# A change to a kernel

A Trainium2 kernel in raw Bass. Each change is traced through the code before it is run; then its result is given, and at the end why.

## The inputs

From the reference program:

~~~python
D_MODEL = 1024
BATCH = 1
SEQ = 1024
DEPTH = 1
DEC_BATCH = 8
DEC_SEQ = 4
PAST_LEN = 2048
PAGE_SIZE = 128
ATT_WIDTH = D_MODEL // 2
CONV_WIDTH = D_MODEL - ATT_WIDTH
DIFF_HEAD_DIM = 64
ATT_V_DIM = 2 * DIFF_HEAD_DIM
N_ATT_HEADS = ATT_WIDTH // ATT_V_DIM
IN_COLS = 3 * ATT_WIDTH + 2 * CONV_WIDTH
CONV_K = 31
N_BUCKETS = 32
MAX_DISTANCE = 128
N_MEM = 256
N_X_HEADS = 4
X_HEAD_DIM = D_MODEL // N_X_HEADS
D_FF = ((8 * D_MODEL + 3 * 256 - 1) // (3 * 256)) * 256
Q_BLOCK = 128
RMS_EPS = 1e-6
LN_EPS = 1e-5
ATT_SCALE = DIFF_HEAD_DIM ** -0.5
X_SCALE = X_HEAD_DIM ** -0.5
kernel_name = "hymba_diffattn_conformer_step"
~~~

The reference program's inputs, by name, type and shape:

~~~text
x_prompt: float32 [1, 1024, 1024]
x_sample: float32 [8, 4, 1024]
mem_prompt: float32 [1, 256, 1024]
cache_k: float32 [1, 160, 128, 4, 128]
cache_v: float32 [1, 160, 128, 4, 128]
state_conv: float32 [1, 8, 30, 512]
cache_mem_k: float32 [1, 8, 256, 4, 256]
cache_mem_v: float32 [1, 8, 256, 4, 256]
page_table: int32 [8, 16]
rel_bias_table: float32 [32, 4]
norm_mix_pre: float32 [1, 1024]
norm_mix_post: float32 [1, 1024]
w_in: float32 [1, 1024, 2560]
lambda_q1: float32 [1, 64]
lambda_k1: float32 [1, 64]
lambda_q2: float32 [1, 64]
lambda_k2: float32 [1, 64]
subln_g: float32 [1, 128]
dw_w: float32 [1, 31, 512]
dw_b: float32 [1, 512]
conv_ln_g: float32 [1, 512]
conv_ln_b: float32 [1, 512]
beta_att: float32 [1, 512]
beta_conv: float32 [1, 512]
w_out: float32 [1, 1024, 1024]
norm_x_pre: float32 [1, 1024]
norm_x_post: float32 [1, 1024]
w_xq: float32 [1, 1024, 1024]
w_xk: float32 [1, 1024, 1024]
w_xv: float32 [1, 1024, 1024]
w_xo: float32 [1, 1024, 1024]
norm_ffn_pre: float32 [1, 1024]
norm_ffn_post: float32 [1, 1024]
w_gate: float32 [1, 1024, 2816]
w_up: float32 [1, 1024, 2816]
w_down: float32 [1, 2816, 1024]
~~~

## The kernel

This version passes the check below. Parts that the changes do not touch are left out, as marked.

~~~python
import math
from contextlib import ExitStack
import numpy as np
import concourse.bass as bass
from concourse import mybir
F32 = mybir.dt.float32
F32R = mybir.dt.float32r
I32 = mybir.dt.int32
ALU = mybir.AluOpType
ACT = mybir.ActivationFunctionType
AX = mybir.AxisListType
ds = bass.ds
P = 128
D = 1024
TP = 1024
DB, DS = 8, 4
TS = DB * DS
T = TP + TS
KT = D // P
CHUNK = T // 3
NH = 4
CT = 4
CK = 31
PAGES = 16
NBUCKET = 32
NMEM = 256
DFF = 2816
QT = TP // P
ROWS = 8
SC = DB * NH * ROWS
SCALE = 64 ** -0.5
XSCALE = 256 ** -0.5
LAM_INIT = 0.8 - 0.6 * math.exp(0.0)
RMS_EPS, LN_EPS = 1e-6, 1e-5
MASKED = -1e30
GROUPS = [8, 8, 6]
PHASES = [("in", 10), ("out", 4), ("mem", 8), ("xq", 4), ("xo", 4),
# ... lines 38 to 43 left out
TILE0 = {k: 2 * v for k, v in PAIR0.items()}
ALL_TILES = 2 * _n
VROW = {"mix_pre": 0, "mix_post": 8, "x_pre": 16, "x_post": 24, "ffn_pre": 32, "ffn_post": 40,
        "subln": 48, "dw_b": 49, "ln_g": 53, "ln_b": 57, "b_att": 61, "b_conv": 65}
NVEC = 69
# ... lines 49 to 67 left out
def hymba_step(nc, io):
    ctx = ExitStack()
    with ctx:
        def sem(name):
            return ctx.enter_context(nc.semaphore(name))
        base = (nc.sbuf_base + 31) // 32 * 32
        XB = KT * T * 4
        R1, R2A, R2B, R3 = base, base + 2 * XB, base + 3 * XB, base + 4 * XB
        RW = R3 + XB
        RC = RW + 32768
        TB4 = T * 4
        def at(name, shape, dt, off):
            return nc.alloc_sbuf_tensor_at(name, shape, dt, offset=off)
        XH = at("XH", [P, KT, T], F32R, R1)
        XL = at("XL", [P, KT, T], F32R, R1 + XB)
        H = at("H", [P, KT, T], F32, R2A)
        QK = at("QK", [P, KT, T], F32, R2A)
        Y = at("Y", [P, KT, T], F32, R3)
        HH = at("HH", [P, 8, T], F32R, R2A)
        HL = at("HL", [P, 8, T], F32R, R2B)
        RAW = [at(f"RAW{i}", [P, 8, 256], F32, RW + 8192 * i) for i in range(2)]
        WH = [at(f"WH{i}", [P, 8, P], F32R, RW + 16384 + 4096 * i) for i in range(2)]
        WL = [at(f"WL{i}", [P, 8, P], F32R, RW + 24576 + 4096 * i) for i in range(2)]
        IDENT = at("IDENT", [P, P], F32, RC)
        ONES = at("ONES", [P, P], F32, RC + 512)
        VECS = at("VECS", [P, 72], F32, RC + 1024)
        DW = at("DW", [P, 128], F32, RC + 1312)
        SMALL = at("SMALL", [P, 128], F32, RC + 1824)
        BIAST = at("BIAST", [P, NH, 256], F32, RC + 2336)
        TA = at("TA", [P, T], F32, RC + 2336)
        TB = at("TB", [P, T], F32, RC + 2336 + TB4)
        SB15 = at("SB15", [P, NH, 2, DS], F32, RC + 6432)
        NB = at("NB", [TS, DS, NH], F32, RC + 6560)
        KTOK = at("KTOK", [P, QT, P], F32, RC + 6656)
        SNEW = at("SNEW", [TS, SC], F32, RC + 6656)
        B4 = at("B4", [P, 4, NH * ROWS], F32, RC + 6656 + 1024)
        PM = at("PM", [P, SC], F32, RC + 6656 + 2048)
        QBS = at("QBS", [P, NH * (32 + ROWS)], F32, RC + 6656 + 3072)
        SNR = at("SNR", [P, 2, TS], F32, RC + 6656 + 3712)
        VROWS = at("VROWS", [NVEC, P], F32, R1)
        DWROWS = at("DWROWS", [CK * CT, P], F32, R1 + 512)
        LROWS = at("LROWS", [1, 4, 64], F32, R1 + 1024)
        TAB = at("TAB", [NBUCKET + 1, NH], F32, R1 + 2048)
        HOT = at("HOT", [NBUCKET + 1, 1024], F32, R1 + 2304)
        BVEC = at("BVEC", [NH, 384], F32, R1 + 6400)
        STATE = at("STATE", [120, 2, 512], F32, R1 + 8192)
        XIN = [at(f"XIN{i}", [P, D], F32, R3 + 4096 * i) for i in range(4)]
        XSIN = at("XSIN", [TS, D], F32, R3 + 16384)
        GP = at("GP", [P, CT, CK - 1 + TP], F32, R2B)
        GS = at("GS", [P, CT, DB, CK - 1 + DS], F32, R2B + 16864)
        ST = [at(f"ST{i}", [P, T], F32, R2B + 21216 + TB4 * i) for i in range(2)]
        KNEW = at("KNEW", [TS, 512], F32, R2B + 21216 + 2 * TB4)
        VNEW = at("VNEW", [TS, 512], F32, R2B + 21216 + 2 * TB4 + 2048)
        VTOK = at("VTOK", [P, QT, 512], F32, R3)
        CY = at("CY", [P, CT, T], F32, R3 + 16384)
        PT = at("PT", [P, P], I32, R2B + 21216 + 2 * TB4)[64:65, :]
        OTHER = at("OTHER", [TS, DB], F32, RC + 1824 + 352)
        VS = at("VS", [P, NH, TS], F32, R3 + 33280)
        OSB = at("OSB", [P, P], F32, R3 + 33280)
        PG = at("PG", [P, PAGES, 512], F32, R1)
        SD = at("SD", [P, 2, PAGES * P], F32, R1 + 32768)
        CNEW = at("CNEW", [P, CT, TS], F32, R1 + 36864)
        CTOK = at("CTOK", [TS, 2, 512], F32, R1 + 32768)
        KTS = [at(f"KTS{i}", [P, 512], F32, R1 + 49152 + 2048 * i) for i in range(2)]
        VST = [at(f"VST{i}", [P, 8, 32], F32, R1 + 49152 + 1024 * i) for i in range(2)]
        OB = at("OB", [P, 512], F32, R1 + 51200)
        PB = [at("PB0", [P, 2, TP], F32, R1 + 53248), at("PB1", [P, 2, TP], F32, R2B + 21216)]
        WT = at("WT", [P, QT, P], F32, R1 + 61440)
        QZ = at("QZ", [P, 2, P], F32, R1 + 65536)
        QB = at("QB", [P, DB, NH, ROWS], F32, R1 + 66560)
        def norm_scratch(tag, off, off2):
            t = [at(f"{tag}{i}", [P, T], F32, off + TB4 * i) for i in range(4)]
            u = [at(f"{tag}t{i}", [P, T], F32, off2 + TB4 * i) for i in range(2)]
            return t + u
        N0 = [None] + [at(f"N0{i}", [P, T], F32, R3 + 20480 + TB4 * i) for i in range(3)] \
            + [at(f"N0t{i}", [P, T], F32, R2B + 21216 + TB4 * i) for i in range(2)]
        NM = norm_scratch("NM", R2B + 16384, RC + 2336)
        MG = [at(f"MG{i}", [P, T], F32, R2B + 21216 + TB4 * i) for i in range(2)] \
            + [at(f"MGt{i}", [P, T], F32, RC + 2336 + TB4 * i) for i in range(2)]
        SEL = at("SEL", [P, NH, P], F32, R3)
        MRAW = at("MRAW", [P, 2, D], F32, R2B + 8192)
        KMT = at("KMT", [P, KT, NMEM], F32, R2B)
        VM = at("VM", [P, 2, D], F32, R2B + 8192)
        MH = at("MH", [P, KT, NMEM], F32R, R1)
        ML = at("ML", [P, KT, NMEM], F32R, R1 + 8192)
        VMT = at("VMT", [P, KT, NMEM], F32, R1 + 16384)
        KMTOK = at("KMTOK", [P, 2, D], F32, R1 + 24576)
        CKV = [at(f"CKV{i}", [P, 2, D], F32, R1 + 8192 * i) for i in range(2)]
        Q2S = [at(f"Q2S{i}", [P, KT, P], F32, R1 + 16384 + 4096 * i) for i in range(2)]
        XP = [at(f"XP{i}", [P, NH, NMEM], F32, R1 + 24576 + 4096 * i) for i in range(2)]
        XPT = [at(f"XPT{i}", [P, 8, P], F32, R1 + 32768 + 4096 * i) for i in range(2)]
        CKT = [at(f"CKT{i}", [P, 2, NMEM], F32, R1 + 40960 + 2048 * i) for i in range(2)]
        XS = at("XS", [P, NMEM], F32, R1 + 45056)
        OX = at("OX", [P, NMEM], F32, R1 + 46080)
        YZ = at("YZ", [P, KT, DB * (TS + DS)], F32, R1 + 49152)
        PTZ = at("PTZ", [P, 2, NH, DB * (TS + DS)], F32, R1 + 58368)
        HST = [at(f"HST{i}", [P, KT, P], F32, R1 + 4096 * i) for i in range(2)]
        OUTS = [at(f"OUTS{i}", [P, D], F32, R1 + 8192 + 4096 * i) for i in range(2)]
        PS = ctx.enter_context(nc.psum_tensor("PS", [P, 8, 512], F32))
        PSF = PS[:, :, :].rearrange("p b n -> p (b n)")
        hD = nc.dram_tensor("h_spill", (P, KT * T), F32, kind="Internal").ap()
        bD = nc.dram_tensor("bias_rows", (NH, P, 384), F32, kind="Internal").ap()
        EPS, LEPS = SMALL[:, 0:1], SMALL[:, 1:2]
        NLAM = SMALL[:, 2:3]
        LAMW = SMALL[0:1, 4:12]
        GATT = SMALL[:, 12:16]
# ... lines 174 to 177 left out
        RAT = [SMALL[:, 36 + i:37 + i] for i in range(2)]
        DMX, DMXN = SMALL[:, 40:42], SMALL[:, 42:44]
        DNM, DSUM, DSUMN, DRS = (SMALL[:, 80 + 2 * i:82 + 2 * i] for i in range(4))
        XMX = [SMALL[:, 44 + 4 * i:48 + 4 * i] for i in range(2)]
        XNM = [SMALL[:, 52 + 4 * i:56 + 4 * i] for i in range(2)]
        XSUM = [SMALL[:, 60 + 4 * i:64 + 4 * i] for i in range(2)]
        XRS = [SMALL[:, 68 + 4 * i:72 + 4 * i] for i in range(2)]
        XMXS, XNMS, XSUMS, XRSS = (SMALL[:, 76 + i:77 + i] for i in range(4))
        def vec(name, i=0):
            c = VROW[name] + i
            return VECS[:, c:c + 1]
        def bc3(ps_first):
            return PS[:, ps_first:ps_first + 3, 0:CHUNK]
        def slot(h, qb):
            return QT * h + QT - 1 - qb
        def groups(qb):
            return [(0, min(4, qb + 1))] + ([(4, qb + 1)] if qb >= 4 else [])
        def group0(h, qb):
            return 12 * h + (2 * (QT - 1 - qb) if qb >= 4 else 8 + 3 - qb)
        PAGE_BANK = [5, 5, 5, 4, 4, 4, 5, 5]
        def own_columns(ap):
            return ap.rearrange("p c (b w) -> p c b w", w=TS + DS)[:, :, :, 0:DS]
        def tok3(ap):
            return ap.rearrange("p (c n) -> p c n", c=3)
# ... lines 202 to 204 left out
        tile_done = sem("tile_done")
        psum_free = sem("psum_free")
        AHEAD_RAW, AHEAD = 4, 2
# ... lines 208 to 223 left out
        h_back = sem("h_back")
        def norm_sems(tag):
            steps = ([] if tag == "mix" else ["y_summed", "y_root", "y_scaled", "h_new", "h_new_v"]) \
                + ([] if tag == "end" else ["squared", "summed", "root", "scaled"])
            return {n: sem(f"{tag}_{n}") for n in steps}
        inverse = sem("inverse")
        n_mix, n_x, n_ffn, n_end = (norm_sems(tag) for tag in ("mix", "x", "ffn", "end"))
        in_hi = sem("in_hi")
        in_lo = sem("in_lo")
        IN = {"mix": 0, "out": KT, "x": 2 * KT, "xo": 3 * KT, "ffn": 4 * KT}
        OF = {"mix": n_mix, "x": n_x, "ffn": n_ffn}
# ... lines 235 to 286 left out
        YN = {"out": 0, "xo": KT, "d2": 2 * KT}
# ... lines 288 to 309 left out
        xsm_v = sem("xsm_v")
        xsm_a = sem("xsm_a")
        xsm_p = sem("xsm_p")
        hid_hi = sem("hid_hi")
        hid_lo = sem("hid_lo")
        e_staged = sem("e_staged")
        e_turned = sem("e_turned")
# ... lines 317 to 319 left out
        SET_BVEC, SET_ALL = 7, 12
        SM_NEG, SM_ALL = 9, 13
        SM_EXP, SM_TURNED = 4, 12
        DEC_ALL = 5
        MGP_VAR, MGP_HEAD, MGP_WIDE = 1, 1 + CT, 1 + CT + NH
        MGA_ROOT, MGA_HEAD, MGA_ROOTH = CT + 1, CT + 1, CT + NH + 2
        MGV_INV, MGV_INVH = CT + 1, 2 * CT + 2
        WIDE_BANK, WIDE_AFTER = (3, 0, 3, 3), (0, 0, 1, 3)
        XSM_ALL = 9
        STORED_MIXER, OUT_STORES = 6, 7
        @block.sync
        def _(sp):
            def pair_in(p, slot, halves, first=False):
                if not first:
                    sp.wait_ge(split_done, 2 * p - 2 + AHEAD_RAW)
                for dst, src in halves:
                    sp.dma_start(dst, src).then_inc(raw_landed[slot], 16)
            def columns(w, slot, col):
                rows = w.rearrange("(k p) n -> p k n", p=P)
                kt = w.shape[0] // P
                return [(RAW[slot][:, a:b, :], rows[:, a:b, ds(col, 256)])
                        for a, b in ((0, kt // 2), (kt // 2, kt))]
            def two(w, slot, col0, w1, col1):
                return [(RAW[slot][:, :, 128 * n:128 * n + 128],
                         x.rearrange("(k p) n -> p k n", p=P)[:, :, ds(c, 128)])
                        for n, (x, c) in enumerate(((w, col0), (w1, col1)))]
            def stream(w, name, col=0):
                with sp.Fori(0, PAIRS[name] // 2) as i:
                    for s in range(2):
                        pair_in(PAIR0[name] + 2 * i + s, s, columns(w, s, col + 512 * i + 256 * s))
# ... lines 350 to 353 left out
            GA, GG = 3 * 512, 4 * 512
# ... lines 355 to 370 left out
            def page_in(cache, b, j):
                page = sp.value_load(PT[:, ds(PAGES * b + j, 1)], min_val=0, max_val=n_pages - 1)
                src = cache[0].rearrange("n s h d -> n s (h d)")[ds(page, 1), :, :].rearrange("n s d -> (n s) d")
                sp.dma_start(PG[:, j, :], src).then_inc(pg_in[j], 16)
# ... lines 375 to 411 left out
            def store(dst, src, s=outs):
                pool.dma_start(dst, src).then_inc(s, 16)
# ... lines 414 to 473 left out
            def residual(norm, first=False):
                if first:
                    pool.wait_ge(h_back, 16)
                for k in range(0, KT, 2):
                    pool.wait_ge(norm["y_scaled"], k + 1)
                    pool.tensor_tensor(H[:, k, :], H[:, k, :], Y[:, k, :], ALU.add).then_inc(norm["h_new"], 1)
# ... lines 480 to 522 left out
        def _(act):
            def copy(dst, src, **kw):
                return act.activation(dst, src, ACT.Copy, **kw)
            def load(dst, src, s=rows_in):
                act.dma_start(dst, src).then_inc(s, 16)
# ... lines 528 to 552 left out
            copy(H[:, :, TP:T], PS[:, 0, 0:KT * TS].rearrange("p (k t) -> p k t", t=TS)).then_inc(x_taken_a, 1)
            def root(dst, src, s, width=D, eps=EPS):
                act.activation(dst, src, ACT.Sqrt, scale=1.0 / width, bias=eps).then_inc(s, 1)
            def pre_norm(norm, scratch, joined=True):
                r, sq, pr = scratch[1], scratch[2:4], scratch[4:6]
                for k in range(KT):
                    if joined:
                        act.wait_ge(norm["h_new" if k % 2 == 0 else "h_new_v"], k // 2 + 1)
                    if k >= 2:
                        act.wait_ge(norm["summed"], k - 1)
                    act.activation(sq[k % 2][:, :], H[:, k, :], ACT.Square).then_inc(norm["squared"], 1)
                act.wait_ge(norm["summed"], KT)
                root(tok3(r[:, :]), bc3(3), norm["root"])
                for k in range(KT):
                    act.wait_ge(norm["scaled"], k + 1)
                    copy(XH[:, k, :], pr[k % 2][:, :]).then_inc(in_hi, 1)
            def post_norm(norm, scratch):
                act.wait_ge(norm["y_summed"], 1)
                root(tok3(scratch[0][:, :]), bc3(0), norm["y_root"])
            act.wait_ge(x_taken_v, QT)
# ... lines 573 to 578 left out
            for c in range(CT):
                act.activation(CY[:, c, :], CY[:, c, :], ACT.Identity, bias=vec("dw_b", c)).then_inc(cy_ok, 1)
            t0 = TILE0["in"]
            with act.Fori(0, CT) as i:
                act.wait_ge(tile_done, t0 + 2 * i + 1 + AHEAD)
                act.wait_ge(glu_done, 2 * i)
                copy(tok3(ST[0][:, :]), bc3(0)).then_inc(psum_free, 1)
                act.wait_ge(tile_done, t0 + 2 * i + 2 + AHEAD)
                act.activation(tok3(ST[1][:, :]), bc3(3), ACT.Sigmoid).then_inc(psum_free, 1)
            act.wait_ge(glu_done, 2 * CT)
            act.wait_ge(h_spilled, 16)
            with act.Fori(0, NH // 2) as i:
                for s in range(2):
                    t = 8 + 2 * i + s
                    act.wait_ge(tile_done, t0 + t + 1 + AHEAD)
                    copy(tok3(ST[s][:, :]), bc3(3 * s)).then_inc(kv_staged, 1)
                    copy(tok3(QK[:, ds(2 * i + s, 1), :].rearrange("p a t -> p (a t)")), bc3(3 * s))\
                        .then_inc(psum_free, 1)
# ... lines 597 to 620 left out
            def att_exp(h, qb, m):
                r = qb % 2
                n = P * (qb + 1)
                act.wait_ge(negmax, slot(h, qb) + 1)
                act.activation(PB[r][:, m, 0:n], PSF[:, TP * m:TP * m + n], ACT.Exp, bias=NMX2[r][:, m:m + 1],
                               scale=SCALE, accum_out=SUM2[r][:, m:m + 1]).then_inc(p_done, 1)
            def att_take(h, qb):
                s = slot(h, qb)
                for g, (a, b) in enumerate(groups(qb)):
                    act.wait_ge(w_turned, group0(h, qb) + g + 1)
                    if g == 0:
                        act.wait_ge(pv_done, s)
                    copy(WT[:, a:b, :].rearrange("p a t -> p (a t)"), PS[:, 4, 0:P * (b - a)]).then_inc(wt_ok, 1)
                act.wait_ge(pv_done, s + 1)
                act.wait_ge(rsum, s + 1)
                act.wait_ge(o_turned, s)
                copy(OSB[:, :], PS[:, 5, 0:P], scale=RS2[qb % 2][:, 0:1]).then_inc(o_ok, 1)
            def half_pages(batch, half, a, b):
                for j in range(a, b):
                    act.wait_ge(k_turned, PAGES * batch + 8 * half + j + 1)
                    copy(KTS[j % 2][:, :], PS[:, 6 + j % 2, :]).then_inc(k_taken, 1)
# ... lines 642 to 693 left out
            def take_y(name):
                t1 = TILE0[name]
                with act.Fori(0, KT // 2) as i:
                    for s in range(2):
                        n = 2 * i + s
                        act.wait_ge(y_added, YN[name] + n)
                        act.wait_ge(tile_done, t1 + n + 1 + AHEAD)
                        act.activation(tok3(TA[:, :]), bc3(3 * s), ACT.Square).then_inc(y_squared, 1)
                        copy(tok3(Y[:, ds(n, 1), :].rearrange("p a t -> p (a t)")), bc3(3 * s)).then_inc(psum_free, 1)
            act.wait_ge(outs, 16 * STORED_MIXER)
            take_y("out")
# ... lines 705 to 709 left out
            def mem_tile(i, s, dst):
                act.wait_ge(tile_done, t1 + i + s + 1 + AHEAD)
                copy(dst, PS[:, 3 * s, 0:NMEM]).then_inc(psum_free, 1)
            for base_t, dst in ((0, KMT), (KT, VMT)):
                with act.Fori(0, KT // 2) as i:
# ... lines 715 to 719 left out
                copy(dst[:, n % 2, :].rearrange("p (a d) -> p a d", a=2), PS[:, 6:8, :]).then_inc(memkv_taken, 1)
            act.wait_ge(memkv_turned, 4)
            act.wait_ge(mem_k_out, 16)
            pre_norm(n_x, NM)
            t1 = TILE0["xq"]
            with act.Fori(0, KT // 2) as i:
                for s in range(2):
                    act.wait_ge(tile_done, t1 + 2 * i + s + 1 + AHEAD)
                    copy(tok3(Y[:, ds(2 * i + s, 1), :].rearrange("p a t -> p (a t)")), bc3(3 * s)).then_inc(psum_free, 1)
            act.wait_ge(psum_free, TILE0["xo"] + AHEAD)
            act.wait_ge(tile_done, TILE0["xo"] + AHEAD)
            act.wait_ge(mem_v_out, 16)
            def stage_query(q):
                copy(Q2S[q % 2][:, :, :], Y[:, :, P * q:P * q + P]).then_inc(q2_ok, 1)
# ... lines 734 to 758 left out
            for k in range(KT):
                act.wait_ge(xsm_v, XSM_ALL)
                act.wait_ge(x_out, QT)
                copy(XH[:, k, :], Y[:, k, :]).then_inc(in_hi, 1)
            take_y("xo")
            post_norm(n_ffn, NM)
            pre_norm(n_ffn, NM)
            done = 0
            for g, n in enumerate(GROUPS):
                t1 = TILE0[f"g{g}"]
                with act.Fori(0, n) as i:
                    act.wait_ge(tile_done, t1 + 2 * i + 1 + AHEAD)
                    act.wait_ge(psum_free, t1 + 2 * i + AHEAD)
                    act.activation(tok3(TA[:, :]), bc3(0), ACT.Silu).then_inc(psum_free, 1)
                    act.wait_ge(psum_free, t1 + 2 * i + 2 + AHEAD)
                    if g == 0:
                        act.wait_ge(h_spilled, 32)
                    copy(HH[:, ds(i, 1), :].rearrange("p a t -> p (a t)"), TB[:, :]).then_inc(hid_hi, 1)
                if g == 0:
                    t1 = TILE0["d0"]
                    with act.Fori(0, KT // 2) as i:
                        for s in range(2):
                            act.wait_ge(tile_done, t1 + 2 * i + s + 1 + AHEAD)
                            copy(tok3(Y[:, ds(2 * i + s, 1), :].rearrange("p a t -> p (a t)")), bc3(3 * s))\
                                .then_inc(psum_free, 1)
                if g == 2:
                    for n in range(KT):
                        act.wait_ge(psum_free, TILE0["d2"] + n + 1 + AHEAD)
                        act.wait_ge(y_added, YN["d2"] + n)
                        act.activation(TA[:, :], Y[:, n, :], ACT.Square).then_inc(y_squared, 1)
                done += n
            post_norm(n_end, NM)
            act.wait_ge(n_end["h_new"], KT // 2)
            act.wait_ge(n_end["h_new_v"], KT // 2)
            with act.Fori(0, QT // 2) as i:
                for s in range(2):
# ... lines 795 to 797 left out
        def _(dve):
            def split_at(t_base, i4, v):
                slot = (v // 2) % 2
                t = t_base + 4 * i4 + v
                raw = RAW[slot][:, :, P * (v % 2):P * (v % 2) + P]
                dve.wait_ge(raw_landed[slot], 32 * (t_base // 4 + v // 4 + 1) + 32 * i4)
                dve.wait_ge(tile_done, t + 1)
                dve.tensor_copy(WH[v % 2][:, :, :], raw).then_inc(hi_done, 1)
                dve.wait_ge(hi_done, t + 1)
                dve.tensor_tensor(WL[v % 2][:, :, :], raw, WH[v % 2][:, :, :].bitcast(F32), ALU.subtract)\
                    .then_inc(split_done, 1)
# ... lines 809 to 836 left out
            with dve.Fori(0, 2) as i:
                for j in range(4):
                    dve.wait_ge(x_turned, 4 * i + j + 1)
                    dve.tensor_copy(H[:, 4:8, ds(512 * i + P * j, P)],
                                    PS[:, 2 * j + 1, :].rearrange("p (k t) -> p k t", t=P)).then_inc(x_taken_v, 1)
            def pre_norm(name, scratch, gain):
                norm, first = OF[name], IN[name]
                r, pr = scratch[1], scratch[4:6]
                dve.wait_ge(norm["root"], 1)
                dve.reciprocal(r[:, :], r[:, :]).then_inc(inverse, 1)
                dve.wait_ge(inverse, {"mix": 1, "x": 3, "ffn": 5}[name])
                def low(k):
                    dve.wait_ge(in_hi, first + k + 1)
                    dve.tensor_tensor(XL[:, k, :], pr[k % 2][:, :], XH[:, k, :].bitcast(F32), ALU.subtract)\
                        .then_inc(in_lo, 1)
                for k in range(KT):
                    if k >= 2:
                        dve.wait_ge(in_lo, first + k - 1)
                    dve.scalar_tensor_tensor(out=pr[k % 2][:, :], in0=H[:, k, :], scalar=vec(gain, k), in1=r[:, :],
                                             op0=ALU.mult, op1=ALU.mult).then_inc(norm["scaled"], 1)
                    if k >= 1:
                        low(k - 1)
                low(KT - 1)
            def post_norm(norm, scratch, gain, spills=16):
                r = scratch[0]
                dve.wait_ge(norm["y_root"], 1)
                dve.reciprocal(r[:, :], r[:, :]).then_inc(inverse, 1)
                dve.wait_ge(inverse, {"mix_post": 2, "x_post": 4, "ffn_post": 6}[gain])
                for k in range(KT):
                    dve.scalar_tensor_tensor(out=Y[:, k, :], in0=Y[:, k, :], scalar=vec(gain, k), in1=r[:, :],
                                             op0=ALU.mult, op1=ALU.mult).then_inc(norm["y_scaled"], 1)
                    for n in ([k - 1] if k % 2 == 0 and k else [k] if k == KT - 1 else []):
                        dve.wait_ge(norm["y_scaled"], n + 1)
                        dve.wait_ge(h_back, spills)
                        dve.tensor_tensor(H[:, n, :], H[:, n, :], Y[:, n, :], ALU.add).then_inc(norm["h_new_v"], 1)
            for v in range(2):
                split_at(0, 0, v)
            pre_norm("mix", N0, "mix_pre")
            with dve.Fori(0, CT // 2) as i:
                for s in range(2):
                    split_at(0, i, 2 * s + 2)
                    split_at(0, i, 2 * s + 3)
                    pair = 2 * i + s
                    dve.wait_ge(psum_free, 4 * i + 2 * s + 2 + AHEAD)
                    a, b = ST[0], ST[1]
                    dve.tensor_tensor(GP[:, ds(pair, 1), CK - 1:CK - 1 + TP].rearrange("p a t -> p (a t)"),
                                      a[:, 0:TP], b[:, 0:TP], ALU.mult).then_inc(glu_done, 1)
                    dve.tensor_tensor(GS[:, ds(pair, 1), :, CK - 1:CK - 1 + DS].rearrange("p a b t -> p (a b) t"),
                                      a[:, TP:T].rearrange("p (b t) -> p b t", t=DS),
                                      b[:, TP:T].rearrange("p (b t) -> p b t", t=DS), ALU.mult).then_inc(glu_done, 1)
            def conv(j):
                dve.wait_ge(conv_step, 8 * j)
                for c in range(CT):
                    w = DW[:, ds(CT * j + c, 1)]
                    dve.scalar_tensor_tensor(out=CY[:, c, 0:TP], in0=GP[:, c, ds(j, TP)], scalar=w,
                                             in1=CY[:, c, 0:TP], op0=ALU.mult, op1=ALU.add).then_inc(conv_step, 1)
                    y = CY[:, c, TP:T].rearrange("p (b t) -> p b t", t=DS)
                    dve.scalar_tensor_tensor(out=y, in0=GS[:, c, :, ds(j, DS)], scalar=w, in1=y,
                                             op0=ALU.mult, op1=ALU.add).then_inc(conv_step, 1)
# ... lines 896 to 903 left out
            def att_out(h, qb):
                s = slot(h, qb)
                dve.wait_ge(o_turned, s + 1)
                dve.tensor_copy(QK[:, ds(NH + h, 1), P * qb:P * qb + P].rearrange("p a t -> p (a t)"),
                                PS[:, 4, 0:P]).then_inc(att_ok, 1)
# ... lines 909 to 933 left out
            def stage_batch(b):
                dve.tensor_copy(QBS[:, :].rearrange("p (h w) -> p h w", w=32 + ROWS)[:, :, 0:ROWS],
                                QB[:, ds(b, 1), :, :].rearrange("p a h r -> p (a h) r")).then_inc(qbs_ok, 1)
            def scores_out(i, e):
                rows = slice(32 * (e // 2), 32 * (e // 2) + 32)
                for first, last in ((0, 3), (3, 6), (6, 8)):
                    a = 1024 * (e % 2) + P * first
                    w = P * (last - first)
                    dve.wait_ge(s_done, PAGES * 4 * i + 8 * e + last)
                    dve.tensor_copy(SD[rows, ds(i, 1), a:a + w].rearrange("p g n -> p (g n)"),
                                    PS[rows, PAGE_BANK[first], P:P + w]).then_inc(s_taken, 1)
# ... lines 945 to 1031 left out
            def low_conv(c):
                dve.wait_ge(in_hi, IN["out"] + c + 1)
                dve.scalar_tensor_tensor(out=XL[:, NH + c, :], in0=CY[:, c, :], scalar=vec("b_conv", c),
                                         in1=XH[:, NH + c, :].bitcast(F32), op0=ALU.mult, op1=ALU.subtract)\
                    .then_inc(in_lo, 1)
# ... lines 1037 to 1046 left out
            def add_y(name, last=False, accumulate=False):
                t1 = TILE0[name]
                dve.memset(TB[:, :], 0.0).then_inc(squares_zero, 1)
                dve.wait_ge(squares_zero, YN[name] // KT + 1)
                def tile(i, v, ahead):
                    if ahead:
                        split_at(t1, i, v + 2)
                    n = 4 * i + v
                    if accumulate:
                        dst = Y[:, ds(n, 1), :].rearrange("p a t -> p (a t)") if not isinstance(n, int) else Y[:, n, :]
                        dve.wait_ge(tile_done, t1 + n + 1 + AHEAD)
                        dve.tensor_tensor(tok3(dst), bc3(3 * (v % 2)), tok3(dst), ALU.add).then_inc(psum_free, 1)
                    dve.wait_ge(y_squared, YN[name] + n + 1)
                    dve.wait_ge(y_added, YN[name] + n)
                    dve.tensor_tensor(TB[:, :], TB[:, :], TA[:, :], ALU.add).then_inc(y_added, 1)
                if last:
                    for v in range(4):
                        tile(0, v, True)
                    for v in range(4):
                        tile(1, v, v < 2)
                else:
                    with dve.Fori(0, KT // 4) as i:
                        for v in range(4):
                            tile(i, v, True)
# ... lines 1071 to 1077 left out
                for v in range(4):
                    split_at(TILE0["mem"], i, v + 2)
            dve.wait_ge(memkv_turned, 4)
            pre_norm("x", NM, "x_pre")
            with dve.Fori(0, PAIRS["xq"] // 2) as i:
                for v in range(4):
                    split_at(TILE0["xq"], i, v + 2)
            def cross_weights(q, s):
                dve.wait_ge(xs_done, q + 1)
                sc = PSF[:, 1024 * s:1024 * s + 1024].rearrange("p (h n) -> p h n", h=NH)
                dve.tensor_reduce(XMX[s], sc, AX.X, ALU.max).then_inc(xq_v, 1)
                dve.wait_ge(xq_v, 2 * q + 1)
                dve.tensor_scalar(XNM[s], XMX[s], -XSCALE, None, ALU.mult).then_inc(x_negmax, 1)
                dve.wait_ge(x_p, NH * q + NH)
                dve.reciprocal(XRS[s], XSUM[s]).then_inc(xq_v, 1)
                dve.wait_ge(xq_v, 2 * q + 2)
                dve.tensor_tensor(XP[s][:, :, :], XP[s][:, :, :], XRS[s].unsqueeze(2).to_broadcast([P, NH, NMEM]),
                                  ALU.mult).then_inc(x_pn, 1)
            def cross_out(q, first_token):
                dve.wait_ge(x_pv, q + 1)
                dve.tensor_copy(Y[:, :, ds(first_token, P)],
                                PS[:, 6:8, :].rearrange("p a (k t) -> p (a k) t", t=P)).then_inc(x_out, 1)
# ... lines 1100 to 1110 left out
            dve.wait_ge(xsm_v, 1)
            dve.tensor_scalar(XNMS, XMXS, -XSCALE, None, ALU.mult).then_inc(xsm_v, 1)
            dve.wait_ge(xsm_a, 1)
            dve.reciprocal(XRSS, XSUMS).then_inc(xsm_v, 1)
            dve.wait_ge(xsm_v, 3)
            dve.tensor_scalar(XS[:, :], XS[:, :], XRSS, None, ALU.mult).then_inc(xsm_v, 1)
            dve.wait_ge(xsm_p, 1)
            dve.wait_ge(yz_ok, 2)
# ... lines 1119 to 1127 left out
            for k in range(KT):
                dve.wait_ge(in_hi, IN["xo"] + k + 1)
                dve.tensor_tensor(XL[:, k, :], Y[:, k, :], XH[:, k, :].bitcast(F32), ALU.subtract).then_inc(in_lo, 1)
            add_y("xo")
            post_norm(n_ffn, NM, "x_post")
            pre_norm("ffn", NM, "ffn_pre")
            done = 0
            for g, n in enumerate(GROUPS):
                t1 = TILE0[f"g{g}"]
                assert t1 % 4 == 0
                def hidden(i, s, n0):
                    f = 2 * i + s
                    split_at(t1, i, 2 * s + 2)
                    split_at(t1, i, 2 * s + 3)
                    dve.wait_ge(psum_free, t1 + 2 * f + 1 + AHEAD)
                    dve.wait_ge(tile_done, t1 + 2 * f + 2 + AHEAD)
                    dve.wait_ge(hid_lo, n0 + f)
                    dve.tensor_tensor(tok3(TB[:, :]), bc3(3), tok3(TA[:, :]), ALU.mult).then_inc(psum_free, 1)
                    dve.wait_ge(hid_hi, n0 + f + 1)
                    dve.tensor_tensor(HL[:, ds(f, 1), :].rearrange("p a t -> p (a t)"), TB[:, :],
                                      HH[:, ds(f, 1), :].rearrange("p a t -> p (a t)").bitcast(F32),
                                      ALU.subtract).then_inc(hid_lo, 1)
                with dve.Fori(0, n // 2) as i:
                    for s in range(2):
# ... lines 1152 to 1155 left out
                    with dve.Fori(0, KT // 4) as i:
                        for v in range(4):
                            split_at(t1, i, v + 2)
                elif g == 1:
                    with dve.Fori(0, KT // 4) as i:
                        for v in range(4):
                            split_at(t1, i, v + 2)
                            dst = tok3(Y[:, ds(4 * i + v, 1), :].rearrange("p a t -> p (a t)"))
                            dve.wait_ge(tile_done, t1 + 4 * i + v + 1 + AHEAD)
                            dve.tensor_tensor(dst, bc3(3 * (v % 2)), dst, ALU.add).then_inc(psum_free, 1)
                else:
                    dve.wait_ge(hid_lo, done)
                    add_y("d2", last=True, accumulate=True)
            post_norm(n_end, NM, "ffn_post", spills=32)
# ... lines 1170 to 1179 left out
        def _(pe):
            pe.sem_inc(tile_done, AHEAD)
            def turn(dst, src):
                k = src.shape[0]
                return pe.transpose(dst, src, IDENT[0:k, 0:k])
            def tile(t, u, xh, xl, kt=KT, chunks=3, width=CHUNK):
                pe.wait_ge(split_done, t + 1 + AHEAD_RAW)
                pe.wait_ge(psum_free, t + 1)
                for c in range(chunks):
                    cols = slice(width * c, width * c + width)
                    out = PS[:, 3 * u + c, 0:width]
                    for k in range(kt):
                        pe.matmul(out, WH[u][:, k, :], xh[:, k, cols], start=(k == 0), stop=False)
                        pe.matmul(out, WH[u][:, k, :], xl[:, k, cols], start=False, stop=False)
                        mm = pe.matmul(out, WL[u][:, k, :], xh[:, k, cols], start=False, stop=(k == kt - 1))
                mm.then_inc(tile_done, 1)
# ... lines 1196 to 1208 left out
            def input_of(name):
                def wait(k):
                    pe.wait_ge(in_hi, IN[name] + k + 1)
                    pe.wait_ge(in_lo, IN[name] + k + 1)
                return wait
            def project(name, xh, xl, arrives=None, order=None, **kw):
                first = 0
                if arrives is not None:
                    first_tile(TILE0[name], xh, xl, arrives, order=order, **kw)
                    tile(TILE0[name] + 1, 1, xh, xl, **kw)
                    first = 1
                with pe.Fori(first, PAIRS[name]) as i:
                    for u in range(2):
                        tile(TILE0[name] + 2 * i + u, u, xh, xl, **kw)
# ... lines 1223 to 1254 left out
            def sum_over_channels(first, src, start, stop):
                for c in range(3):
                    mm = pe.matmul(PS[:, first + c, 0:CHUNK], ONES[:, :], src[:, CHUNK * c:CHUNK * c + CHUNK],
                                   start=start, stop=stop)
                return mm
            def pre_norm(norm, scratch):
                pe.wait_ge(x_taken_v, QT)
                for k in range(KT):
                    pe.wait_ge(norm["squared"], k + 1)
                    sum_over_channels(3, scratch[2 + k % 2], k == 0, k == KT - 1).then_inc(norm["summed"], 1)
            pre_norm(n_mix, N0)
            t0 = TILE0["in"]
            first_tile(t0, XH, XL, input_of("mix"))
# ... lines 1268 to 1299 left out
            def scores(h, qb):
                s = slot(h, qb)
                n = P * (qb + 1)
                pe.wait_ge(qz_ok, 2 * s + 2)
                pe.wait_ge(p_done, 2 * s)
                for m in range(2):
                    for a in range(0, n, 512):
                        w = min(512, n - a)
                        x = pe.matmul(PS[:, 2 * m + a // 512, 0:w], QZ[:, m, :],
                                      QK[:, ds(h, 1), a:a + w].rearrange("p a t -> p (a t)"), start=True, stop=True)
                x.then_inc(qk_done, 1)
# ... lines 1311 to 1315 left out
                def turn_group(g, a, b):
                    pe.wait_ge(wt_ok, g0 + g)
                    for k in range(a, b):
                        x = turn(PS[:, 4, P * (k - a):P * (k - a) + P], PB[qb % 2][:, 0, P * k:P * k + P])
                    x.then_inc(w_turned, 1)
                def values(g, a, b):
                    pe.wait_ge(wt_ok, g0 + g + 1)
                    for k in range(a, b):
                        x = pe.matmul(PS[:, 5, 0:P], WT[:, k, :], VTOK[:, k, ds(P * h, P)],
                                      start=(k == 0), stop=(k == qb))
                    return x
# ... lines 1327 to 1335 left out
            def turn_out(h, qb):
                pe.wait_ge(o_ok, slot(h, qb) + 1)
                turn(PS[:, 4, 0:P], OSB[:, :]).then_inc(o_turned, 1)
# ... lines 1339 to 1402 left out
            def value_pages(h, e):
                b, half = e // 2, e % 2
                pe.wait_ge(v_staged, QT * h + e + 1 - 2 * QT)
                for j in range(8):
                    r = 8 * half + j
                    pe.wait_ge(pg_in[r], 16 * DB + 16 * (4 * h - 8 + b) + 16)
                    pe.matmul(PS[32 * b:32 * b + 32, 7, :], VST[half][:, j, :], PG[:, r, :],
                              start=(r == 0), stop=(r == PAGES - 1)).then_inc(v_used, 1)
# ... lines 1411 to 1449 left out
            project("out", XH, XL, input_of("out"), order=list(range(NH, KT)) + list(range(NH)))
            def post_norm(norm, name):
                pe.wait_ge(y_added, YN[name] + KT)
                sum_over_channels(0, TB, True, True).then_inc(norm["y_summed"], 1)
            pe.wait_ge(mem_in, 16)
            for k in range(KT):
# ... lines 1456 to 1461 left out
            pe.wait_ge(mem_lo, KT)
            pe.wait_ge(n_x["y_root"], 1)
            project("mem", MH, ML, chunks=1, width=NMEM)
            for n in range(4):
                src = KMT if n < 2 else VMT
                pe.wait_ge(psum_free, TILE0["xq"] + AHEAD)
                pe.wait_ge(memkv_taken, n)
                for k in range(KT):
                    x = turn(PS[:, 6 + k // 4, P * (k % 4):P * (k % 4) + P], src[:, k, P * (n % 2):P * (n % 2) + P])
                x.then_inc(memkv_turned, 1)
            pre_norm(n_x, NM)
            project("xq", XH, XL, input_of("x"))
            pe.wait_ge(memkv_taken, 4)
            pe.wait_ge(psum_free, TILE0["xo"] + AHEAD)
            def cross_scores(q, s):
                pe.wait_ge(q2_ok, q + 1)
                if not isinstance(q, int) or q >= 2:
                    pe.wait_ge(x_p, NH * (q - 1))
                for h in range(NH):
                    for k in range(2):
                        x = pe.matmul(PSF[:, 1024 * s + NMEM * h:1024 * s + NMEM * h + NMEM], Q2S[s][:, 2 * h + k, :],
                                      KMT[:, 2 * h + k, :], start=(k == 0), stop=(k == 1))
                x.then_inc(xs_done, 1)
# ... lines 1485 to 1511 left out
            def memory_scores(n):
                b, h = divmod(n, NH)
                pe.wait_ge(ck_taken, n + 1)
                for d in range(2):
                    x = pe.matmul(PS[32 * h:32 * h + 32, 0, 0:NMEM], YZ[:, 2 * h + d, TS * b:TS * b + TS],
                                  CKT[n % 2][:, d, :], start=(b == 0 and d == 0), stop=(b == DB - 1 and d == 1))
                return x
# ... lines 1519 to 1551 left out
            post_norm(n_ffn, "xo")
            pre_norm(n_ffn, NM)
            done = 0
            def hidden_of(first):
                def wait(k):
                    pe.wait_ge(hid_hi, first + k + 1)
                    pe.wait_ge(hid_lo, first + k + 1)
                return wait
            for g, n in enumerate(GROUPS):
# ... lines 1561 to 1575 left out
_INS = ["x_prompt", "x_sample", "mem_prompt", "cache_k", "cache_v", "state_conv", "cache_mem_k", "cache_mem_v",
# ... lines 1577 to 1580 left out
_OUTS = [("y_prompt", (1, TP, D)), ("y_sample", (DB, DS, D)), ("k_prompt", (1, 1, TP, NH, P)),
# ... lines 1582 to 1584 left out
def kernel(**inputs):
# ... lines 1586 to 1590 left out
    for name in _INS + ["hot", "other"]:
        a = {"hot": hot, "other": other}[name] if name in ("hot", "other") else np.ascontiguousarray(inputs[name])
        arrays[f"in_{name}"] = a
        io[name] = nc.dram_tensor(f"in_{name}", a.shape, mybir.dt.from_np(a.dtype), kind="ExternalInput").ap()
    for name, shape in _OUTS:
        io[name] = nc.dram_tensor(f"out_{name}", shape, F32, kind="ExternalOutput").ap()
# ... lines 1597 to 1600 left out
~~~

## The check

Each version is built for the chip and then run in the instruction-level simulator with its race detector on. The run must end, and the outputs must be finite and agree with the reference within bounds. A version can fail by a data race, a semaphore race, a deadlock, NaN or inf, wrong values, a read of memory that it has not written, or a refusal by the build. The simulator fills memory that was never written with NaN and refuses most reads of bytes that still belong to an earlier tile.

## Change 1, to the kernel above

~~~diff
--- before.py
+++ after.py
@@ -224,7 +224,7 @@
         h_back = sem("h_back")
         def norm_sems(tag):
             steps = ([] if tag == "mix" else ["y_summed", "y_root", "y_scaled", "h_new", "h_new_v"]) \
-                + ([] if tag == "end" else ["squared", "summed", "root", "scaled"])
+                + ([] if tag == "end" else ["squared", "summed", "root"]) + (["scaled"] if tag == "mix" else [])
             return {n: sem(f"{tag}_{n}") for n in steps}
         inverse = sem("inverse")
         n_mix, n_x, n_ffn, n_end = (norm_sems(tag) for tag in ("mix", "x", "ffn", "end"))
@@ -310,6 +310,8 @@
         xsm_v = sem("xsm_v")
         xsm_a = sem("xsm_a")
         xsm_p = sem("xsm_p")
+        silu_ok = sem("silu_ok")
+        gate_ok = sem("gate_ok")
         hid_hi = sem("hid_hi")
         hid_lo = sem("hid_lo")
         e_staged = sem("e_staged")
@@ -566,6 +568,16 @@
                 for k in range(KT):
                     act.wait_ge(norm["scaled"], k + 1)
                     copy(XH[:, k, :], pr[k % 2][:, :]).then_inc(in_hi, 1)
+            def late_norm(norm, scratch, gain):
+                sq = scratch[2:4]
+                for k in range(KT):
+                    act.wait_ge(norm["h_new" if k % 2 == 0 else "h_new_v"], k // 2 + 1)
+                    if k >= 2:
+                        act.wait_ge(norm["summed"], k - 1)
+                    act.activation(sq[k % 2][:, :], H[:, k, :], ACT.Square).then_inc(norm["squared"], 1)
+                    act.activation(XH[:, k, :], H[:, k, :], ACT.Identity, scale=vec(gain, k)).then_inc(in_hi, 1)
+                act.wait_ge(norm["summed"], KT)
+                root(tok3(TB[:, :]), bc3(3), norm["root"])
             def post_norm(norm, scratch):
                 act.wait_ge(norm["y_summed"], 1)
                 root(tok3(scratch[0][:, :]), bc3(0), norm["y_root"])
@@ -720,12 +732,7 @@
                 copy(dst[:, n % 2, :].rearrange("p (a d) -> p a d", a=2), PS[:, 6:8, :]).then_inc(memkv_taken, 1)
             act.wait_ge(memkv_turned, 4)
             act.wait_ge(mem_k_out, 16)
-            pre_norm(n_x, NM)
-            t1 = TILE0["xq"]
-            with act.Fori(0, KT // 2) as i:
-                for s in range(2):
-                    act.wait_ge(tile_done, t1 + 2 * i + s + 1 + AHEAD)
-                    copy(tok3(Y[:, ds(2 * i + s, 1), :].rearrange("p a t -> p (a t)")), bc3(3 * s)).then_inc(psum_free, 1)
+            late_norm(n_x, NM, "x_pre")
             act.wait_ge(psum_free, TILE0["xo"] + AHEAD)
             act.wait_ge(tile_done, TILE0["xo"] + AHEAD)
             act.wait_ge(mem_v_out, 16)
@@ -762,18 +769,17 @@
                 copy(XH[:, k, :], Y[:, k, :]).then_inc(in_hi, 1)
             take_y("xo")
             post_norm(n_ffn, NM)
-            pre_norm(n_ffn, NM)
+            late_norm(n_ffn, NM, "ffn_pre")
             done = 0
             for g, n in enumerate(GROUPS):
                 t1 = TILE0[f"g{g}"]
                 with act.Fori(0, n) as i:
-                    act.wait_ge(tile_done, t1 + 2 * i + 1 + AHEAD)
-                    act.wait_ge(psum_free, t1 + 2 * i + AHEAD)
-                    act.activation(tok3(TA[:, :]), bc3(0), ACT.Silu).then_inc(psum_free, 1)
+                    act.wait_ge(psum_free, t1 + 2 * i + 1 + AHEAD)
+                    act.activation(TA[:, :], TA[:, :], ACT.Silu).then_inc(silu_ok, 1)
                     act.wait_ge(psum_free, t1 + 2 * i + 2 + AHEAD)
                     if g == 0:
                         act.wait_ge(h_spilled, 32)
-                    copy(HH[:, ds(i, 1), :].rearrange("p a t -> p (a t)"), TB[:, :]).then_inc(hid_hi, 1)
+                    copy(HH[:, ds(i, 1), :].rearrange("p a t -> p (a t)"), TA[:, :]).then_inc(hid_hi, 1)
                 if g == 0:
                     t1 = TILE0["d0"]
                     with act.Fori(0, KT // 2) as i:
@@ -857,6 +863,15 @@
                     if k >= 1:
                         low(k - 1)
                 low(KT - 1)
+            def late_norm(norm, name, gain):
+                for k in range(KT):
+                    dve.wait_ge(in_hi, IN[name] + k + 1)
+                    dve.scalar_tensor_tensor(out=XL[:, k, :], in0=H[:, k, :], scalar=vec(gain, k),
+                                             in1=XH[:, k, :].bitcast(F32), op0=ALU.mult, op1=ALU.subtract)\
+                        .then_inc(in_lo, 1)
+                dve.wait_ge(norm["root"], 1)
+                dve.reciprocal(TB[:, :], TB[:, :]).then_inc(inverse, 1)
+                dve.wait_ge(inverse, {"x": 3, "ffn": 5}[name])
             def post_norm(norm, scratch, gain, spills=16):
                 r = scratch[0]
                 dve.wait_ge(norm["y_root"], 1)
@@ -1078,10 +1093,13 @@
                 for v in range(4):
                     split_at(TILE0["mem"], i, v + 2)
             dve.wait_ge(memkv_turned, 4)
-            pre_norm("x", NM, "x_pre")
+            late_norm(n_x, "x", "x_pre")
             with dve.Fori(0, PAIRS["xq"] // 2) as i:
                 for v in range(4):
                     split_at(TILE0["xq"], i, v + 2)
+                    dve.wait_ge(tile_done, TILE0["xq"] + 4 * i + v + 1 + AHEAD)
+                    dve.tensor_tensor(tok3(Y[:, ds(4 * i + v, 1), :].rearrange("p a t -> p (a t)")), bc3(3 * (v % 2)),
+                                      tok3(TB[:, :]), ALU.mult).then_inc(psum_free, 1)
             def cross_weights(q, s):
                 dve.wait_ge(xs_done, q + 1)
                 sc = PSF[:, 1024 * s:1024 * s + 1024].rearrange("p (h n) -> p h n", h=NH)
@@ -1130,7 +1148,7 @@
                 dve.tensor_tensor(XL[:, k, :], Y[:, k, :], XH[:, k, :].bitcast(F32), ALU.subtract).then_inc(in_lo, 1)
             add_y("xo")
             post_norm(n_ffn, NM, "x_post")
-            pre_norm("ffn", NM, "ffn_pre")
+            late_norm(n_ffn, "ffn", "ffn_pre")
             done = 0
             for g, n in enumerate(GROUPS):
                 t1 = TILE0[f"g{g}"]
@@ -1138,13 +1156,18 @@
                 def hidden(i, s, n0):
                     f = 2 * i + s
                     split_at(t1, i, 2 * s + 2)
+                    dve.wait_ge(tile_done, t1 + 2 * f + 1 + AHEAD)
+                    dve.wait_ge(hid_hi, n0 + f)
+                    dve.wait_ge(hid_lo, n0 + f)
+                    dve.tensor_tensor(tok3(TA[:, :]), bc3(0), tok3(TB[:, :]), ALU.mult).then_inc(psum_free, 1)
                     split_at(t1, i, 2 * s + 3)
-                    dve.wait_ge(psum_free, t1 + 2 * f + 1 + AHEAD)
+                    dve.wait_ge(silu_ok, n0 + f + 1)
+                    dve.tensor_tensor(TA[:, :], TA[:, :], TB[:, :], ALU.mult).then_inc(gate_ok, 1)
+                    dve.wait_ge(gate_ok, n0 + f + 1)
                     dve.wait_ge(tile_done, t1 + 2 * f + 2 + AHEAD)
-                    dve.wait_ge(hid_lo, n0 + f)
-                    dve.tensor_tensor(tok3(TB[:, :]), bc3(3), tok3(TA[:, :]), ALU.mult).then_inc(psum_free, 1)
+                    dve.tensor_tensor(tok3(TA[:, :]), bc3(3), tok3(TA[:, :]), ALU.mult).then_inc(psum_free, 1)
                     dve.wait_ge(hid_hi, n0 + f + 1)
-                    dve.tensor_tensor(HL[:, ds(f, 1), :].rearrange("p a t -> p (a t)"), TB[:, :],
+                    dve.tensor_tensor(HL[:, ds(f, 1), :].rearrange("p a t -> p (a t)"), TA[:, :],
                                       HH[:, ds(f, 1), :].rearrange("p a t -> p (a t)").bitcast(F32),
                                       ALU.subtract).then_inc(hid_lo, 1)
                 with dve.Fori(0, n // 2) as i:
@@ -1470,6 +1493,7 @@
                     x = turn(PS[:, 6 + k // 4, P * (k % 4):P * (k % 4) + P], src[:, k, P * (n % 2):P * (n % 2) + P])
                 x.then_inc(memkv_turned, 1)
             pre_norm(n_x, NM)
+            pe.wait_ge(n_x["root"], 1)
             project("xq", XH, XL, input_of("x"))
             pe.wait_ge(memkv_taken, 4)
             pe.wait_ge(psum_free, TILE0["xo"] + AHEAD)
@@ -1552,6 +1576,7 @@
             post_norm(n_ffn, "xo")
             pre_norm(n_ffn, NM)
             done = 0
+            pe.wait_ge(n_ffn["root"], 1)
             def hidden_of(first):
                 def wait(k):
                     pe.wait_ge(hid_hi, first + k + 1)
~~~

### Trace

1. The hunks, in order.
- `norm_sems`: "scaled" now exists only for "mix".
- New semaphores `silu_ok`, `gate_ok`.
- ACT `late_norm`: squares into `scratch[2:4]`, writes `XH` = H·gain (`in_hi`), Sqrt of banks 3-5 into `TB` (`root`).
- ACT xq: `late_norm` replaces `pre_norm`, and the drain loop of the xq tiles is gone.
- ACT ffn: Silu in place on `TA` after a `psum_free` wait. The waits `tile_done t1+2i+1+AHEAD` and `psum_free t1+2i+AHEAD` and the bank 0-2 drain are gone. `HH` is copied from `TA`.
- DVE `late_norm`: `XL` from H and XH, reciprocal of `TB`, `inverse` 3 and 5.
- DVE xq: drains each tile into `Y` times `TB`, with `psum_free`.
- DVE `hidden`: drains the gate banks into `TA`, multiplies by `TB`, then by the up banks.
- PE: waits for `root` before xq and before the ffn tiles.

2. Arithmetic. r depends on the token only, so (W·(H·gain))·r equals the old product. `TB` viewed by `tok3` is 3 × 352, as is `bc3`. In the ffn, `TA` = gate·r, then silu, then ·r, then ·up: silu(gate·r)·(up·r). Values are right.

3. Scale and operands. `ACT.Identity` with a [P,1] scale: the Trainium skill allows per-partition pointer scales on ScalarE. `XL` uses mult then subtract with XH bitcast, as `low_conv` does. Each new DVE operation has at most one PSUM input, within the skill's PSUM rule. Closed.

4. Does `XH` get overwritten too early at x? XH covers R1..R1+33792, where MH, ML, VMT and KMTOK lie. Before `late_norm`, ACT has `act.wait_ge(memkv_turned, 4)` (PE has finished with MH, ML and VMT) and `act.wait_ge(mem_k_out, 16)`. Closed. XL follows `in_hi`, so it inherits that order. H read by DVE: ACT waited on `h_new` or `h_new_v` for that k before raising `in_hi`. Closed.

5. Is `TB` free when ACT writes the root? Its last use was the channel sum by PE, which raises `y_summed`; ACT's `y_root` and everything after follow it. DVE waits `root`, inverts, then waits `inverse` 3 or 5; the order mix 1, mix_post 2, x 3, x_post 4, ffn 5, ffn_post 6 agrees. `TB` is next cleared by `add_y` on DVE after its uses. The d0 and d1 branches printed do not touch it.

6. Banks 3-5 with the norm sum. `in_hi` no longer follows the root, so tile 1 of xq could overwrite the sums. The new `pe.wait_ge(n_x["root"], 1)` and the one for `n_ffn` close that. `root` needs `summed` = 8, which PE has already issued, so there is no cycle.

7. xq drain by DVE. Tile n: split n+2 waits `tile_done` for tile n; the drain then waits `t1+n+1+AHEAD`, the same tile. For n = 0, 4 and 7 the parity `v % 2` matches u. PE tile n+1 needs split n+1 (previous trip) and tile n-1 freed (previous trip). No cycle. ACT reads Y only after `psum_free >= TILE0["xo"] + AHEAD`. The mem tiles drained by ACT come before the `in_hi` that DVE waits on, so the increments of `psum_free` stay ordered at mem→xq. At xq→xo ACT waits for the full count. Other readers of Y for `YZ` are in lines left out.

8. `hidden`, g0, f = 0. DVE waits tile_done for the gate, writes `TA`, raises `psum_free`. ACT waits `psum_free t1+1+AHEAD`, runs Silu, raises `silu_ok` to 1. DVE multiplies (`gate_ok` 1), waits for itself and the up tile, multiplies, raises `psum_free`. ACT copies HH (`hid_hi` 1); DVE subtracts (`hid_lo` 1). f = 1: the gate write waits hid_hi ≥ 1 and hid_lo ≥ 1, so both readers of `TA` are done. Last f = 7 is the same. PE tile 2f+2 needs 2f freed, and split 2f+3 needs only tile 2f+1. No cycle inside a group.

9. Who drains across group borders? `psum_free` is one count that both ACT and DVE raise, and PE tile t waits `psum_free >= t + 1`. Taking AHEAD = 2 as initial credit, that is t-1 frees, meant to be tiles 0..t-2. That meaning holds only if frees come in tile order.
- xo→g0: ACT drained xo before the norms. Ordered.
- g0→d0: ACT waits `psum_free t1+2i+2+AHEAD` before its last HH copy, then drains d0. Ordered.
- d0→g1: d0's eight tiles are drained by ACT; g1's gate tile is now drained by DVE. This needs numbers.

10. Let t1 = TILE0["g1"]. Tile t1-1 is d0's n = 7, u = 1, banks 3-5, drained by ACT's `copy(... bc3(3 * s)).then_inc(psum_free, 1)`. Tile t1 (u = 0) starts when `psum_free >= t1+1`, that is with t1-2 freed; ACT may still be copying t1-1. PE finishes t1. DVE runs `split_at(t1, 0, 2)` (raw_landed, tile_done), then waits `tile_done t1+1+AHEAD`, `hid_hi >= 8` and `hid_lo >= 8`. Those eight `hid_hi` came in g0, before ACT began d0. DVE then raises `psum_free`.

11. Does any wait place ACT's drain of t1-1 before that increment? In the printed d0 branch of DVE there are only `split_at` calls, which wait on PE and DMA. The old code had ACT drain the gate after its own d0 loop, and `act.wait_ge(psum_free, t1 + 2 * i + AHEAD)` covered the DVE side; both are gone and `hidden` received no counterpart. Lines 1152-1155 of DVE and 1561-1575 of PE are left out; no printed line supplies the order.

12. Consequence: PE's wait for tile t1+1, `psum_free >= t1 + 2`, needs t1 frees. They can be 0..t1-1 (ACT's last) or 0..t1-2 plus t1 (DVE's). The wait can be met by either engine's increment. In the second case PE writes banks 3-5 while ACT still reads them, a collision by the skill's PSUM page. On a usual schedule the long tile t1 lets ACT finish first, so values would be right, but only timing does it.

13. d1→g2: both drains are DVE's, in order. g2→d2 also DVE. g1→d1: DVE too. So d0→g1 is the only unordered hand-over.

14. Removed `scaled` for x and ffn: every printed use is in the mix path; Pool and SP lines left out could name it, but none printed does.

15. Ranking: the unordered increments of `psum_free` by ACT and DVE at d0→g1 are there on every schedule; the overwrite of banks 3-5 is the possible result. The forecast is a semaphore race first, with a data race on those banks as the alternative label.

Verdict before the run: it fails with a semaphore race (chance of passing: 14 in 100).

### Result

The version failed with a semaphore race.

~~~text
SemaphoreRace: DVE (I-6539) increments semaphore 105:psum_free from 86 to 87 and is not ordered after PE (I-12040)'s wait for it >= 86, which can be met by Activation (I-3472) (incremented it to 86) and also by this update: on hardware the wait may pass after either.
~~~

## Trying a fix

Steps 9 to 12 found this. With `t1` = 84 for g1, ACT's increment to 86 drains tile 83, DVE's to 87 drains gate tile 84, and PE's wait for 86 is tile 85's. DVE's drain needs the lost order after ACT's.

~~~diff
--- before.py
+++ after.py
@@ -1158,4 +1158,5 @@
                     split_at(t1, i, 2 * s + 2)
                     dve.wait_ge(tile_done, t1 + 2 * f + 1 + AHEAD)
+                    dve.wait_ge(psum_free, t1 + 2 * f + AHEAD)
                     dve.wait_ge(hid_hi, n0 + f)
                     dve.wait_ge(hid_lo, n0 + f)
~~~

At g1's first gate DVE now waits for 86, so its increment to 87 follows every increment that PE's wait counted. ACT's drain of tile 83 needs nothing from this DVE step, so no cycle arises; elsewhere the count is already reached by ordered drains. The d0 entry and xq hand-overs keep their order. The remaining risk is a second fault hidden in later groups or in left-out lines. Chance of passing: 86 in 100.

The patched version passed the check.

The run confirms that the added wait cures the fault, though the patched version was not run on a chip. The number 84 rests on the partly printed `PHASES`, and the message's counts agree with it. The wait runs in each pass of `hidden` but adds order only at g1's first gate. There it gives up the overlap of ACT's last d0 copy with DVE's drain. One wait before g1's loop could serve as well (not run).

## Why change 1 failed

PSUM tiles are handed back through one count, `psum_free`, and PE's `pe.wait_ge(psum_free, t + 1)` is sound only if tiles are freed in order. The message reports that DVE's increment is not ordered after PE's wait. An increment that is ordered neither after the wait nor after the increments that the wait counted may meet it too.

Before the change, ACT drained both d0 and the gate tile, in its own order, and DVE's up drain waited `psum_free, t1 + 2 * f + 1 + AHEAD`.

A chip could be harmed too (not run): PE could write the next tile into banks 3-5 while ACT still read d0's last tile there. The Trainium skill's PSUM page calls that a collision, with an error and wrong reads.

The trace in hindsight. Steps 10 to 12 decided it, and they hold: the two engines that they name are the two in the message.

Step 11 rested partly on left-out lines of DVE and PE, and the message settles that they supply no order. Step 9's initial credit was assumed, and the message's counts agree with it. Step 14's doubt about unseen uses of `scaled` is settled by the patched version, which keeps that removal and passes. The overwrite of banks 3-5 in step 12 was not run.

To carry over. When a change moves the draining of PSUM tiles from one engine to another, check wherever the draining engine of a shared free-count changes that the new engine's first increment is ordered after the increments that a pending wait counts, or after that wait itself, since a wait on the count cannot tell the increments apart.
